# A change to a kernel

A Trainium2 kernel in raw Bass. Each change is traced through the code before it is run; then its result is given, and at the end why.

## The inputs

From the reference program:

~~~python
D_MODEL = 1024
BATCH = 1
SEQ = 512
DEPTH = 2
CTX_LEN = 256
GRID_W = 64
EPS = 1e-6
ROPE_BASE = 10000.0
Q_BLOCK = 128
f32 = jnp.float32
H_A = 4
DH_A = 64
DV_A = 2 * DH_A
A_W = H_A * DV_A
H_B = 4
DH_B = 128
B_W = H_B * DH_B
GDN_CHUNK = 64
CONV_K = 5
H_C = 8
DH_C = 128
WIN_R = 8
WIN_C = 16
MIX_ODD = H_C * DH_C
MIX_EVEN = A_W + B_W
EVEN_IN = 3 * A_W + 4 * B_W + 4 * H_B
EVEN_CUTS = [A_W, 2 * A_W, 3 * A_W, 3 * A_W + 3 * B_W, 3 * A_W + 4 * B_W]
FF_HIDDEN = ((8 * D_MODEL // 3 + 255) // 256) * 256
N_EVEN = (DEPTH + 1) // 2
N_ODD = DEPTH // 2
N_MIXERS = 3
PLE_DIM = 256
D_FF = 4 * D_MODEL
RMS_EPS = 1e-6
SC_WIDTH = 3
ATTN_HEAD_DIM = 128
ATTN_HEADS_PER_GROUP = D_MODEL // ATTN_HEAD_DIM
DILATED_PATTERNS = ((128, 1), (512, 4), (2048, 16))
N_ATTN_GROUPS = len(DILATED_PATTERNS)
ROPE_THETA = 500000.0
ROPE_DIM = ATTN_HEAD_DIM // 4
D_RNN = 1280
N_LRU_BLOCKS = 10
LRU_BLOCK = D_RNN // N_LRU_BLOCKS
LRU_CONV_WIDTH = 4
LRU_C = 8.0
_drawn_inputs = setup_inputs
def setup_inputs(seed=0):
    out = dict(first_inputs(seed))
    for name, value in second_inputs(seed + 1).items():
        if name != "x":
            out[name + "_2"] = value
    return out
def setup_inputs(seed=0):
    import zlib
    import numpy as np
    out = dict(_drawn_inputs(seed))
    spreads = {}
    factors = {'norm_mix': 7.424,
     'norm_ffn': 4.554,
     'diff_qk_gain': 8.0,
     'diff_lambda': 8.0,
     'diff_subln': 52.936,
     'gdn_norm': 8.0,
     'na_qk_gain': 8.0,
     'na_rpb': 64.0,
     'norm_ple_2': 200.0,
     'norm_mix_2': 7.492,
     'norm_mlp_2': 33.485,
     'p_2': 8.0,
     'attn_w_qkv_2': 3.185,
     'attn_w_o_2': 3.198,
     'ple_w_gate_2': 8.0,
     'ple_w_proj_2': 8.0}
    for name, (base, spread) in spreads.items():
        noise = np.random.default_rng([zlib.crc32(name.encode()), seed]).standard_normal(out[name].shape)
        drawn = base * np.exp(spread * noise) if base else spread * noise
        out[name] = __import__('jax').numpy.asarray(drawn.astype(out[name].dtype))
    for name, factor in factors.items():
        out[name] = (out[name] * factor).astype(out[name].dtype)
    return out
~~~

## The kernel

This version passes the check below. Parts that the changes do not touch are left out, as marked.

~~~python
from contextlib import ExitStack
import numpy as np
import concourse.bass as bass
from concourse import mybir
P = 128
D = 1024
KD = D // P
LAT, CTX = 512, 256
T = LAT + CTX
NT = T // P
HD = 128
FF = 2816
KF = FF // P
MLP = 4096
KM = MLP // P
GRID = 64
H_EVEN, H_ODD = 4, 8
EVEN_V, EVEN_B, EVEN_GATES = 1024, 1536, 3584
CONV, SCONV = 5, 3
OPS_STEPS = 9
LEVELS = 7
# ... lines 22 to 27 stand in the diff
LAM_INIT = 0.2
NRES = 4
RPB_R, RPB_C = 15, 31
RPB_PAD = 64
BW = 14 * GRID
F32 = mybir.dt.float32
I32 = mybir.dt.int32
ALU = mybir.AluOpType
ACT = mybir.ActivationFunctionType
AX = mybir.AxisListType.X
ds = bass.ds
def shape_constants():
    c = {}
    p = np.arange(P)
    c["ident"] = np.eye(P)
    c["ones"] = np.ones((P, P))
    c["sel32"] = (p[:, None] % 32 == np.arange(34)[None]) * 1.0
    c["half"] = (p[:, None] // 64 == p[None, :] // 64) * 1.0
    r = np.zeros((P, P))
    e = np.arange(0, P, 2)
    r[e + 1, e] = -1.0
    r[e, e + 1] = 1.0
    c["rotA"] = r
    c["upto"] = np.stack([p[:, None] <= p[None, :], p[:, None] >= p[None, :]], 1) * 1.0
    cols = np.arange(GRID)
    start = np.clip(cols - 8, 0, GRID - 16)
    ok = (cols[None] >= start[:, None]) & (cols[None] < start[:, None] + 16)
    c["near"] = np.tile(np.where(ok, 0.0, -BIGM), (2, 1))
    x = np.add.outer(np.arange(2 * NRES - 1) - 3, NRES * p).ravel()[None]
    ok = (x <= 4 * p[:, None]) & (x >= 4 * p[:, None] - 128)
    c["band"] = np.where(ok, 0.0, -BIGM)
    ok4 = p[None, :] <= p[:, None]
    ok16 = ok4 & ((p[:, None] - p[None, :]) % 4 == 0)
    c["dil"] = np.concatenate([np.where(ok4, 0.0, -BIGM), np.where(ok16, 0.0, -BIGM)], 1)
    inv = np.float32(10000.0) ** (-np.arange(16, dtype=np.float32) / np.float32(16))
    t = np.arange(LAT)
    row, col = (t // GRID).astype(np.float32), (t % GRID).astype(np.float32)
    ang = np.concatenate([row[:, None] * inv, col[:, None] * inv], 1)
    idx = (p % 64) // 2
    c["cosA"] = np.cos(ang)[:, idx].T
    c["sinA"] = np.sin(ang)[:, idx].T
    lev = []
    for b in range(LAST):
        w = 1 << b
        same = p[:, None] // (2 * w) == p[None, :] // (2 * w)
        low = same & (p[:, None] // w % 2 == 1) & (p[None, :] // w % 2 == 0)
        lev.append(np.stack([low.T, low], 1))
    c["levels"] = np.stack(lev, 1).reshape(P, LAST * 2 * P)
    invp = np.zeros((P, 1), np.float32)
    f = np.float32(500000.0) ** (np.float32(-2.0) * np.arange(16, dtype=np.float32) / np.float32(32))
    invp[:16, 0] = f
    invp[32:48, 0] = -f
    c["invp"] = invp
    return {k: np.ascontiguousarray(v.reshape(P, -1), np.float32) for k, v in c.items()}
def offsets(parts):
    at, out = 0, {}
    for name, width in parts:
        out[name] = (at, at + width)
        at += width
    return out, at
CONST_PARTS = [("ident", P), ("ones", P), ("sel32", 34), ("half", P), ("rotA", P), ("upto", 2 * P),
               ("near", GRID), ("dil", 2 * P), ("cosA", LAT), ("sinA", LAT),
               ("levels", LAST * 2 * P), ("invp", 1)]
COL_PARTS = [("norm_mix", 2 * KD), ("norm_ffn", 2 * KD), ("ada_b", 2 * 48), ("c", 2 * KD),
             ("diff_gain", 2), ("subln", 1), ("conv", CONV * 12), ("gdn_norm", 1), ("na_gain", 2),
             ("norm_mix_2", 2 * KD), ("norm_mlp_2", 2 * KD), ("norm_ple_2", 2 * KD),
             ("norm_final_2", KD), ("sconv", SCONV * KD)]
CONST_AT, CONST_N = offsets(CONST_PARTS)
COL_AT, COL_N = offsets(COL_PARTS)
CONST_FIRST = CONST_AT["half"][0]
MOD_FIRST, MOD_STEPS = 16, 5
LINEAR = [("even_qk", 2, 4), ("even_v", 1, 3), ("even_b", 4, 8),
          ("even_out", 2, 4), ("up0", 11, 0), ("down0", 6, 0), ("odd_v", 1, 6),
          ("near_qk", H_ODD // 2, 0), ("odd_out", 2, 4), ("up1", 11, 0), ("down1", 6, 0), ("sc_in", 6, 0),
          ("sc_out", 2, 4), ("mup0", 8, 0), ("mdown0", 8, 0), ("ple0", 2, 0), ("dil", 16, 8),
          ("dil_out", 2, 4), ("mup1", 8, 0), ("mdown1", 8, 0), ("ple1", 2, 0)]
FILLS, BUFS, _f, _b = {}, {}, 0, 0
for _name, _nf, _nb in LINEAR:
    FILLS[_name], BUFS[_name] = _f, _b
    _f, _b = _f + _nf, _b + _nb
# ... lines 108 to 128 left out
def views(nc, ctx):
# ... lines 130 to 138 left out
    psl = ctx.enter_context(nc.psum_tensor("ps_lin", [P, 2, 1024], F32))
# ... lines 140 to 157 left out
    m["levels"] = cut(const, CONST_AT["levels"][0], LAST, 2, P).bitcast(mybir.dt.uint32)
# ... lines 159 to 186 left out
    m["gL"], m["gX"], m["gY"] = (cut(h, i * 1536, 12, P) for i in range(3))
    m["gq"], m["gk"], m["gv"] = ([cut(t, i * T, T) for t in (x, big)] for i in range(3))
    m["kt"], m["gS"] = cut(big, 2304, NT, P), cut(big, 3072, 12, P)
# ... lines 190 to 226 left out
    for name, width in (("down0", T), ("down1", LAT)):
        m["DOWN"][name] = (m["HID"], width, m["STR"]["up" + name[-1]],
# ... lines 229 to 284 left out
def network(nc, a):
    with ExitStack() as ctx:
# ... lines 287 to 293 left out
        CYB, YCYB = ([v[:, u:u + 512] for u in (0, 512)] for v in (psl[:, 0, :], psl[:, 1, :]))
# ... lines 295 to 309 left out
        def _(sp):
# ... lines 311 to 419 left out
            def up_phase(l, prev):
                w = a["ffn_w_in"][l]
                strassen_fills(f"up{l}", prev,
# ... lines 423 to 543 left out
        def _(pe):
# ... lines 545 to 801 left out
            with pe.Fori(0, H_EVEN) as h:
# ... lines 803 to 815 left out
                def scores(i):
# ... lines 817 to 821 left out
                    for mp in range(2):
                        if i:
                            pe.wait_ge(s.d_exp, 12 * h + 2 * (i - 1) + mp + 1)
                        r = slice(64 * mp, 64 * mp + 64)
# ... lines 826 to 830 left out
                def turn(i):
# ... lines 832 to 835 left out
                    for b in range(0 if i < 4 else 4, NT):
                        c = slice(b * P, (b + 1) * P)
                        mm(psc[:, c], PR[z][:, c], m["DG"][:, z, :], start=True, stop=False)
                        last = mm(psc[:, c], PR[z + 1][:, c], m["DG"][:, z + 1, :], start=False, stop=True)
                    last.then_inc(s.d_turn, 1)
                scores(0)
                mod_slot(h, 1)
                for i in range(NT):
                    if i + 1 < NT:
                        scores(i + 1)
                    if i in (2, 4):
                        mod_slot(h, i // 2 + 1)
                    turn(i)
                pe.wait_ge(s.d_pt, 6 * h + 6)
                pe.wait_ge(s.d_v, h + 1)
                steps(psl[:, 0, 0:LAT], [(m["VH"][:, b, :], PT[:, b, 0:LAT]) for b in range(NT)])
                steps(psl[:, 0, LAT:T], [(m["VH"][:, 4 + b, :], m["PTC"][:, b, :]) for b in range(2)])\
                    .then_inc(s.d_pv, 1)
                def out_squares():
                    pe.wait_ge(s.d_osq, h + 1)
                    for u, v in parts(T):
                        last = mm(psc[:, u:v], ones, m["SQ"][:, 0, u:v], start=True, stop=True)
                    last.then_inc(s.d_oms, 1)
                later(h, 1, 1, between=out_squares)
                mod_slot(h, 4)
                pe.wait_ge(s.o_new, h + 1)
                later(h, 1, 0)
                mod_slot(h, 5)
            pe.wait_ge(s.mod_new, H_EVEN)
            gL, gX, gY, gS = (m[k] for k in ("gL", "gX", "gY", "gS"))
            for q in range(2):
                pe.wait_ge(buf_free[q], BUFS["even_out"])
            def over_tokens(places, rows):
                for ps, u, v in places:
                    last = mm(ps, ones, rows[:, u:v], start=True, stop=True)
                return last
            def delta_decay(n, d, places):
                pe.wait_ge(s.r_rb, 2 * n + d + 1)
                over_tokens(places, m["gD"][:, d * NT:(d + 1) * NT, :].rearrange("p a b -> p (a b)"))\
                    .then_inc(s.r_grow, 1)
            def delta_sums(n, j, places):
                pe.wait_ge(s.r_sq, 2 * n + j + 1)
                over_tokens(places, m["SQ"][:, j, :]).then_inc(s.r_ss, 1)
            def delta_out_sums(h, places):
                pe.wait_ge(s.r_osq, h + 1)
                over_tokens(places, m["SQ"][:, 0, :]).then_inc(s.r_oms, 1)
            def delta_head(h):
                gq, gk, gv, qg = (m[k][h % 2] for k in ("gq", "gk", "gv", "qg"))
                n = h + 1 if h + 1 < H_EVEN else None
                pe.wait_ge(s.r_norm, 2 * h + 2)
                if h:
                    pe.wait_ge(s.r_u_out, 12 * h)
                for t in range(NT):
                    c = slice(t * P, (t + 1) * P)
                    last = mm(psc[:, c], gk[:, c], gk[:, c], start=True, stop=True)
                last.then_inc(s.r_kk, 1)
                pe.wait_ge(s.r_diff, 2 * h + 2)
                pe.wait_ge(s.r_qe, 2 * h + 2)
                pe.wait_ge(s.r_conv, h + 1)
                if h:
                    pe.wait_ge(s.r_state, 12 * h)
                    pe.wait_ge(s.r_o, 12 * h)
                for t in range(NT):
                    last = pe.transpose(psl[:, 0, t * P:(t + 1) * P], gv[:, t * P:(t + 1) * P], ident)
                last.then_inc(s.r_vt, 1)
                if h:
                    delta_out_sums(h - 1, SIDE)
                for t in range(NT):
                    last = pe.transpose(psl[:, 1, t * P:(t + 1) * P], gk[:, t * P:(t + 1) * P], ident)
                last.then_inc(s.r_kt, 1)
                if h:
                    pe.wait_ge(s.r_oln, h)
                for t in range(NT):
                    c = slice(t * P, (t + 1) * P)
                    last = mm(psd[:, c], gk[:, c], gq[:, c], start=True, stop=True)
                last.then_inc(s.r_kq, 1)
                def products(e, g):
                    c = 3 * (e - 1) + g
                    if e == 1:
                        pe.wait_ge(s.r_l, 2 * h + (1 if g == 0 else 2))
                    pe.wait_ge(s.r_y, R_Y * h + (min(g + 1, 2) if e == 1 else 2 + c - 2))
                    if c >= 2:
                        pe.wait_ge(s.r_cy_out, R_CY * h + c - 1)
                    else:
# ... lines 920 to 926 stand in the diff
                    pe.wait_ge(s.r_cy_out, R_CY * h + c + 1)
                    pe.wait_ge(s.r_x, R_X * h + (min(g + 1, 2) if e == 1 else 2 + c - 2))
                    if c >= 2:
                        pe.wait_ge(s.r_y, R_Y * h + 2 + c - 1)
                    else:
# ... lines 932 to 966 stand in the diff
                    for g in range(3):
                        updates(e, g)
                    if n is not None and e == 2:
                        pe.wait_ge(s.r_kq_out, 2 * h + 2)
                        delta_sums(n, 0, SIDE)
                    if n is not None and e == 3:
                        pe.wait_ge(s.r_ln, 2 * n + 1)
                        delta_sums(n, 1, SIDE)
                    if n is not None and e == 4:
                        pe.wait_ge(s.r_ln, 2 * n + 2)
                        delta_decay(n, 0, SIDE)
                    if n is not None and e == 5:
                        pe.wait_ge(s.r_qe, 2 * n + 1)
                        delta_decay(n, 1, SIDE)
                for d in range(2):
                    pe.wait_ge(s.r_ops, OPS_STEPS * h + 4 + d)
                    pe.wait_ge(s.r_corner, 2 * h + d + 1)
                    for t in range(NT):
                        j = d * NT + t
                        last = mm(psl[:, d, t * P:(t + 1) * P], m["nwT"][:, j, :], gY[:, j, :], start=True, stop=True)
                    last.then_inc(s.r_w, 1)
                pe.wait_ge(s.r_ops, OPS_STEPS * (h + 1))
                pe.wait_ge(s.r_aqk, 2 * h + 2)
                for i in range(NT):
                    n = 12 * h + 2 * i
                    for d in range(2):
                        j = d * NT + TILES[d][i]
                        at = slice(d * 512, d * 512 + P)
                        if i == 0:
                            pe.wait_ge(s.r_w_out, 2 * h + d + 1)
                        else:
                            pe.wait_ge(s.r_state, n + d - 1)
                        last = mm(psc[:, at], gY[:, j, :], m["bv"][:, j, :], start=True, stop=(i == 0))
                        if i:
                            last = mm(psc[:, at], m["nwT"][:, j, :], m["gst"][:, d, :], start=False, stop=True)
                        last.then_inc(s.r_u, 1)
                    for d in range(2):
                        j = d * NT + TILES[d][i]
                        at = slice(d * 512, d * 512 + P)
                        pe.wait_ge(s.r_u_out, n + d + 1)
                        if i:
                            pe.wait_ge(s.r_o, n + d - 1)
                            mm(psl[:, d, 512:512 + P], m["gst"][:, d, :], qg[:, j, :], start=True, stop=False)
                        mm(psl[:, d, 512:512 + P], m["gu"][:, d, :], m["aqk"][:, j, :], start=(i == 0), stop=True)\
                            .then_inc(s.r_oT, 1)
                        mm(psl[:, d, 0:P], m["kg"][:, j, :], m["gu"][:, d, :], start=True, stop=True)\
                            .then_inc(s.r_kv, 1)
            for d in range(2):
                delta_decay(0, d, DECAY0[d])
            for j in range(2):
                delta_sums(0, j, SUMS0[j])
            for h in range(H_EVEN):
                delta_head(h)
            pe.wait_ge(s.r_u_out, 12 * H_EVEN)
            pe.wait_ge(s.r_state, 12 * H_EVEN)
            pe.wait_ge(s.r_o, 12 * H_EVEN)
            pe.wait_ge(s.o_new, 2 * H_EVEN - 1)
            begun("even_out", 0, 0, 2, T)
            delta_out_sums(H_EVEN - 1, whole(psc))
            begun("even_out", 0, 2, KD - 1, T)
            pe.wait_ge(s.o_new, 2 * H_EVEN)
            cols_phase("even_out", 2, T, O, ahead=1)
            square_sum("ffn0", T)
            strassen("up0", T, "ffn0")
            pe.wait_ge(s.up_new, KF)
            down_phase("down0")
            square_sum("mix1", T)
            values(BUFS["odd_v"], m["WV"], FILLS["odd_v"], norm_of="mix1")
            pe.wait_ge(s.v1_in, 32)
            values(BUFS["odd_v"] + 3, m["WV1"], width=2 * P)
            NPT, SB = m["NPT"], m["SB"]
            def raw_q(h, out):
                pe.wait_ge(ring_full[h % 2], 32 * (FILLS["near_qk"] + h // 2 + 1))
                steps(out, [(WC[h % 2][:, k, 0:P], H[:, k, 0:LAT]) for k in range(KD)]).then_inc(s.a_lin, 1)
            def raw_k(h, k0, k1):
                for k in range(k0, k1):
                    for u, v in parts(T):
                        last = mm(psd[:, u:v], WC[h % 2][:, k, P:2 * P], H[:, k, u:v], start=(k == 0), stop=(k == KD - 1))
                if k1 == KD:
                    last.then_inc(s.a_lin, 1)
# ... lines 1047 to 1165 left out
            def dil_scores(h, i):
# ... lines 1167 to 1169 left out
                r = slice(i * P, (i + 1) * P)
# ... lines 1171 to 1194 left out
            def dil_head(h, before):
                def slot(g):
                    n, e = base + 4 * h + g, ev + 4 * h + g
                    raw, ws, first = WC[g % 2], weights[g % 2], before is None and g == 0
                    def four(out, lhs, rhs, ready):
                        if g == 3:
                            for t in range(2):
                                c = slice(t * P, (t + 1) * P)
# ... lines 1203 to 1252 left out
                def v_tiles(par):
                    for t in (2 * par, 2 * par + 1):
                        tok = slice(t * P, (t + 1) * P)
# ... lines 1256 to 1301 left out
        def _(act):
# ... lines 1303 to 1440 left out
            gS, gD = m["gS"], m["gD"]
# ... lines 1442 to 1491 left out
            def delta_head(h):
# ... lines 1493 to 1504 left out
                for e in range(1, LEVELS):
                    for g in range(3 if e < LAST else 2):
                        c = 3 * (e - 1) + g
                        act.wait_ge(s.r_cy, R_CY * h + c + 1)
                        if e < LAST:
                            fn(four(gS, g), tiles(CYB[c % 2]), ACT.Copy).then_inc(s.r_cy_out, 1)
                        else:
                            lo, up = CORNER[g]
                            fn(half(gS, g)[up, :, lo], corners(CYB[c % 2][up, :]), ACT.Copy).then_inc(s.r_cy_out, 1)
                    if e == LAST:
                        for d in range(2):
                            lo, up = CORNER[d]
                            c = 3 * (LAST - 1) + d
                            act.wait_ge(s.r_ycy, R_CY * h + c + 1)
                            fn(half(m["gY"], d)[up, :, lo], corners(YCYB[c % 2][up, :]), ACT.Copy).then_inc(s.r_corner, 1)
# ... lines 1520 to 1596 left out
            def swiglu(l, width):
                _, _, ev, _ = STRASSEN[f"up{l}"]
# ... lines 1599 to 1601 left out
                strassen(f"up{l}", width, gate)
# ... lines 1603 to 1753 left out
            def dil_head(h, before):
# ... lines 1755 to 1764 left out
                for t in range(2):
                    c = slice(t * P, (t + 1) * P)
# ... lines 1767 to 1780 left out
        def _(dve):
# ... lines 1782 to 2105 left out
            def differences(n, d, places):
                dve.wait_ge(s.r_gh, n + 1)
                dve.wait_ge(s.r_grow, 2 * n + d + 1)
                for ps, u, v in places:
                    c = slice(d * NT + u // P, d * NT + v // P)
# ... lines 2111 to 2123 left out
            def delta_head(h):
                n = h + 1 if h + 1 < H_EVEN else None
                bh, gv = m["bh"][h % 2], m["gv"][h % 2]
                for d in range(2):
                    dve.wait_ge(s.r_kk, h + 1)
                    dve.wait_ge(s.r_decay, 2 * h + d + 1)
                    chain(tt(half(m["gL"], d), tiles(psc[:, 0:T]), half(gD, d), mul))
                    stt(half(m["gL"], d), half(m["gL"], d), -1.0, over_cols(bh[:, d * NT:(d + 1) * NT]), mul, mul)\
# ... lines 2132 to 2134 left out
                    dve.copy_predicated(half(m["gX"], d), over_tiles(m["levels"][:, 0, 1 - d, :]), half(m["gL"], d))\
                        .then_inc(s.r_x, 1)
                    dve.wait_ge(s.r_x, R_X * h + d + 1)
                    dve.transpose(half(m["gY"], d), half(m["gX"], d)).then_inc(s.r_y, 1)
# ... lines 2139 to 2141 left out
                for e in range(1, LEVELS):
                    if n is not None and e >= 5:
                        differences(n, e - 5, SIDE)
                    if 1 < e < LAST:
                        for g in range(3):
                            dve.wait_ge(s.r_y, R_Y * h + 2 + 3 * (e - 2) + g + 1)
                            dve.transpose(four(m["gX"], g), four(m["gY"], g)).then_inc(s.r_x, 1)
                    for g in range(3 if e < LAST else 0):
                        c = 3 * (e - 1) + g
                        dve.wait_ge(s.r_ycy, R_CY * h + c + 1)
                        dve.copy_predicated(by_pair(four(m["gY"], g)), level(e, g), by_pair(tiles(YCYB[c % 2])))\
                            .then_inc(s.r_y, 1)
                    if e == LAST - 1:
                        for d in range(2):
                            a, b = QUARTER[d]
                            dve.wait_ge(s.r_y, R_Y * h + 2 + 3 * (LAST - 1) - 1 + d)
                            dve.transpose(half(m["gX"], d)[b, :, a], half(m["gY"], d)[a, :, b]).then_inc(s.r_x, 1)
# ... lines 2159 to 2214 left out
            def swiglu(l, width):
                _, _, ev, _ = STRASSEN[f"up{l}"]
# ... lines 2217 to 2221 left out
                strassen(f"up{l}", width, lambda i, sl: (SQ[:, sl, 0:width], RS[:, sl, 0:width]), post,
# ... lines 2223 to 2490 left out
        def _(pool):
# ... lines 2492 to 2539 left out
            def eye(h):
                for d in range(2):
                    if h:
                        pool.wait_ge(s.r_ycy, R_CY * h - 1 + d)
                    else:
                        pool.wait_ge(s.r_kk, 1)
                    pool.tensor_copy(half(m["gX"], d), over_tiles(ident)).then_inc(s.r_eye, 1)
# ... lines 2547 to 2555 left out
            def decay_rows(n, h):
# ... lines 2557 to 2560 left out
                for d in range(2):
                    c = slice(d * NT, (d + 1) * NT)
# ... lines 2563 to 2688 left out
~~~

## The check

Each version is built for the chip and then run in the instruction-level simulator with its race detector on. The run must end, and the outputs must be finite and agree with the reference within bounds. A version can fail by a data race, a semaphore race, a deadlock, NaN or inf, wrong values, a read of memory that it has not written, or a refusal by the build. The simulator fills memory that was never written with NaN and refuses most reads of bytes that still belong to an earlier tile. The race detector takes semaphore waits and drains, with what follows from them, as order. Queue order serves between TensorE's matmuls and transposes, except in the row-tile case below; on another engine it does not order a compute instruction's write after an earlier compute instruction's read, whatever the distance. It also counts as data races, when nothing orders them, two engines on one PSUM bank and 32-partition quadrant, reads included; two matmuls from different row tiles of one tiling mode into one bank and quadrant; and two Pool instructions in which different Q7 cores both read or both write the same 16 partitions, the cores being counted from each operand's start partition. A wait on an engine's compute instruction covers its earlier compute instructions. Most reads of SBUF or PSUM bytes last written under another tensor's name are refused, padding included.

## Change 1, to the kernel above

~~~diff
--- before.py
+++ after.py
@@ -22,6 +22,7 @@
 LAST = LEVELS - 1
 R_CY, R_X, R_Y = 3 * (LAST - 1) + 2, 2 + 3 * (LAST - 2) + 2, 2 + 3 * (LAST - 1)
 QUARTER = [(slice(0, 32), slice(32, 64)), (slice(96, 128), slice(64, 96))]
+HALVES = [slice(0, 64), slice(64, 128)]
 CORNER = [(slice(64, 128), slice(0, 64)), (slice(0, 64), slice(64, 128))]
 BIGM = 1.0e30
 LN_EPS = 1e-6
@@ -920,7 +921,9 @@
                         pe.wait_ge(s.r_vt_out, h + 1)
                     for i in range(4):
                         j = 4 * g + i
-                        last = mm(CYB[c % 2][:, i * P:(i + 1) * P], gL[:, j, :], gY[:, j, :], start=True, stop=True)
+                        for r in HALVES:
+                            last = mm(CYB[c % 2][r, i * P + r.start:i * P + r.stop], gL[r, j, r], gY[r, j, r],
+                                      start=True, stop=True)
                     last.then_inc(s.r_cy, 1)
                 def updates(e, g):
                     c = 3 * (e - 1) + g
@@ -932,35 +935,39 @@
                         pe.wait_ge(s.r_kt_out, h + 1)
                     for i in range(4):
                         j = 4 * g + i
-                        last = mm(YCYB[c % 2][:, i * P:(i + 1) * P], gX[:, j, :], gS[:, j, :], start=True, stop=True)
+                        for r in HALVES:
+                            last = mm(YCYB[c % 2][r, i * P + r.start:i * P + r.stop], gX[r, j, r], gS[r, j, r],
+                                      start=True, stop=True)
                     last.then_inc(s.r_ycy, 1)
-                def last_products(d):
-                    lo, up = CORNER[d]
-                    c = 3 * (LAST - 1) + d
-                    pe.wait_ge(s.r_y, R_Y * h + 2 + 3 * (LAST - 1) - 1 + d)
-                    pe.wait_ge(s.r_cy_out, R_CY * h + c - 1)
+                def last_products():
+                    for d in range(2):
+                        c = 3 * (LAST - 1) + d
+                        pe.wait_ge(s.r_y, R_Y * h + 2 + 3 * (LAST - 1) - 1 + d)
+                        pe.wait_ge(s.r_cy_out, R_CY * h + c - 1)
                     for t in range(NT):
-                        j = d * NT + t
-                        last = mm(CYB[c % 2][up, t * 64:(t + 1) * 64], gL[lo, j, up], gY[lo, j, lo],
-                                  start=True, stop=True)
-                    last.then_inc(s.r_cy, 1)
-                def last_updates(d):
-                    lo, up = CORNER[d]
-                    c = 3 * (LAST - 1) + d
-                    pe.wait_ge(s.r_cy_out, R_CY * h + c + 1)
-                    pe.wait_ge(s.r_x, R_X * (h + 1) - 1 + d)
-                    pe.wait_ge(s.r_y, R_Y * h + 2 + c - 1)
+                        for d in range(2):
+                            (lo, up), j = CORNER[d], d * NT + t
+                            last = mm(CYB[(LAST - 1 + d) % 2][up, t * 64:(t + 1) * 64], gL[lo, j, up], gY[lo, j, lo],
+                                      start=True, stop=True)
+                            if t == NT - 1:
+                                last.then_inc(s.r_cy, 1)
+                def last_updates():
+                    for d in range(2):
+                        c = 3 * (LAST - 1) + d
+                        pe.wait_ge(s.r_cy_out, R_CY * h + c + 1)
+                        pe.wait_ge(s.r_x, R_X * (h + 1) - 1 + d)
+                        pe.wait_ge(s.r_y, R_Y * h + 2 + min(c, 3 * (LAST - 1) + 1) - 1)
                     for t in range(NT):
-                        j = d * NT + t
-                        last = mm(YCYB[c % 2][up, t * 64:(t + 1) * 64], gX[up, j, up], gS[up, j, lo],
-                                  start=True, stop=True)
-                    last.then_inc(s.r_ycy, 1)
+                        for d in range(2):
+                            (lo, up), j = CORNER[d], d * NT + t
+                            last = mm(YCYB[(LAST - 1 + d) % 2][up, t * 64:(t + 1) * 64], gX[up, j, up], gS[up, j, lo],
+                                      start=True, stop=True)
+                            if t == NT - 1:
+                                last.then_inc(s.r_ycy, 1)
                 for e in range(1, LEVELS):
                     if e == LAST:
-                        for d in range(2):
-                            last_products(d)
-                        for d in range(2):
-                            last_updates(d)
+                        last_products()
+                        last_updates()
                         continue
                     for g in range(3):
                         products(e, g)
~~~

### Trace

**Step 1, the hunks.**
- Hunk 1: a new constant `HALVES = [slice(0,64), slice(64,128)]`.
- Hunk 2a (`products`): each 128x128x128 matmul into `CYB[c % 2]` becomes two 64-row, 64-column matmuls on the diagonal blocks of `gL` and `gY`. `r_cy` still rises by 1 per call.
- Hunk 2b (`updates`, third hunk's top): the same split for `YCYB[c % 2]` from `gX` and `gS`; `r_ycy` by 1.
- Hunk 2c (`last_products`): both directions in one function, waits first, matmuls alternating d inside t, `r_cy` at t = 5 for each d.
- Hunk 2d (`last_updates`): the same, with `min(c, 3*(LAST-1)+1)` in the `r_y` wait.
- Hunk 2e: the calls at `e == LAST` become two.

**Step 2, is the algebra kept?**
LEVELS = 7, LAST = 6, so `products` runs e = 1..5. The mask of level e has blocks of 2w = 2^(e+1), which is 4 at e = 1, 16 at e = 3 and 64 at e = 5. `gX` starts as identity plus a level-0 part. `gY` is its transpose and, before level 6, grows only through `copy_predicated(... level(e, g) ...)`. Until level 6 both are block diagonal in 64s. The diagonal block of gL^T gY is then gL[r,r]^T gY[r,r], exactly the new operands. The diagonal block of gX^T gS likewise needs only gX[r,r] and gS[r,r]. Off-diagonal results were dropped by the mask. No value is lost.

**Step 3, shapes and placement.**
For i = 3, r = 64:128, the output columns are 448:512 of a 512-column fp32 view, inside one 2 KiB bank. The output has 64 partitions from 64; operands are `[64, 64]`. Partitions start at 0 or 64, legal tile positions, and lhsT and rhs share their start. The passing last level already used such 64-row fp32 matmuls.

**Step 4, do row tiles meet in a bank and quadrant?**
In `products` and `updates`, row tile 0 writes quadrants 0-1 and row tile 64 writes quadrants 2-3. The Trainium skill's PSUM page makes the conflict one of bank and quadrant, so neighbouring halves stay apart. `first_mm` also clears bits only in the written quadrants; every group is a single matmul, so no partial sum can be lost.

The last level crosses: CORNER[0] has lo = 64:128, up = 0:64, so row tile 64 writes quadrants 0-1; d = 1 does the reverse. In level 5, c = 12, 13, 14 use CYB 0, 1, 0, with row tile 0 in quadrants 0-1. Can d = 0 (c = 15, CYB[1]) meet c = 13? `pe.wait_ge(s.r_cy_out, R_CY * h + c - 1)` asks 17h + 14, meaning ACT has copied c = 13 after `r_cy` reached 17h + 14. For d = 1 (c = 16, CYB[0]) the wait is 17h + 15, covering c = 14. The increment sits on the last matmul and matmuls complete in program order, so the other row tile's work is covered. Those crossings are closed by the semaphore.

Inside `last_products`, alternation puts d = 0 in CYB[(5+0)%2 = 1] and d = 1 in CYB[0]: different banks. These equal the old c % 2 for 15 and 16. `last_updates` uses rows `up` and outputs `up`, the same pairing as `updates`, and YCYB[1] and YCYB[0].

**Step 5, counts and cycles at the last level.**
`r_y` per head: 2 transposes plus 15 predicated copies = 17. `last_products` asks 17h + 16 and 17h + 17, both produced by updates up to c = 14, already issued. `r_cy_out` 15 needs only `products(5,2)`. No wait depends on a matmul behind it. `last_updates` asks `r_cy_out` 16, 17; ACT's loop over g = 0, 1 needs only `r_cy` 16, 17. `r_x` asks 16h + 15 and 16h + 16, from the quarter transposes at e = 5, which need `r_y` 16 and 17. The min gives 15 and 16, leaving 16 and 17 as before. The DVE's `differences(n, 1)` at e = 6 needs `r_grow`, sent after e = 5. No deadlock appears.

**Step 6, increments.**
At t = 5, d = 0 increments, then d = 1, in the old order. ACT may read CYB[1] while the d = 1 matmul writes CYB[0]: separate banks. For YCYB the same holds. `eye` of the next head waits `R_CY * h - 1 + d`, thus 17(h-1) + 16 + d: exactly the direction's update, whose `gX` half is no longer read. One more place is the full-array `r_w` matmul after this: `r_corner` and the earlier `r_cy_out` waits cover all four banks it can touch.

**Step 7, who wrote the bytes now skipped?**
ACT still copies `tiles(CYB[c % 2])` whole, and DVE reads `tiles(YCYB[c % 2])` whole. The off-diagonal 64-blocks hold older data. Are they ever unwritten? Transposes `r_vt` and `r_kt` fill columns 0:768 of `psl[:, 0]` and `psl[:, 1]`. Columns 768:1024 belong to CYB[1] and YCYB[1], tiles 2 and 3, and head 0 has no printed writer for them. If nothing wrote them, ACT would read unwritten bytes at c = 1.

**Step 8, evidence for columns 768:1024.**
The linear phases before the delta heads use the same `psl`. `("even_v", 1, 3)` spends 3 buffers on NT = 6 token tiles; A_W = 512, so two 512-column tiles per buffer would fill 1024 columns. Three alternating buffers would cover both halves of `psl`. The function `values` lies in lines left out, so this is inference from counts, not a closed fact. Under it, the stale data is finite and under the same tensor name. No printed line shows an unwritten read.

**Step 9, where does stale data go?**
It reaches only off-diagonal `gS`, which `gS[r, j, r]` never reads at e < 6. At e = 6, the corner `half(gS, g)[up, :, lo]` is rewritten first, then read as `gS[up, j, lo]`. In YCYB the predicate leaves it unselected. Reads of stale bytes follow `r_cy` or `r_ycy`, which cover older TensorE writes. Values stay right.

**Step 10, weighing.**
Algebra, buffer parity, quadrants and counts all hold. The riskiest new access is ACT's whole-tile copy of CYB[1] columns 768:1024 in head 0, resting on the unseen even-value phase; the riskiest ordering, the row-tile crossing at level 6, is closed by `pe.wait_ge(s.r_cy_out, R_CY * h + c - 1)`. The forecast is a pass, with an unwritten read or NaN as the residual risk.

Verdict before the run: it passes the check (chance of passing: 77 in 100).

### Result

The version read memory that it had not written, or went out of bounds.

~~~text
RuntimeError: Attempt to read data for psum tensor ps_lin (id: 1) accessed memory that's partially uninitialized
~~~

## Trying a fix

Step 7 found it: in head 0 the whole-tile copies at c = 1 read off-diagonal blocks of columns 768:1024, and `ps_lin` is the message's tensor. Step 8's cover is likely absent. One full-width product and update there supplies the bytes; later calls stay split.

~~~diff
--- before.py
+++ after.py
@@ -922,5 +922,5 @@
                     for i in range(4):
                         j = 4 * g + i
-                        for r in HALVES:
+                        for r in [slice(0, P)] if h == 0 and c == 1 else HALVES:
                             last = mm(CYB[c % 2][r, i * P + r.start:i * P + r.stop], gL[r, j, r], gY[r, j, r],
                                       start=True, stop=True)
@@ -936,5 +936,5 @@
                     for i in range(4):
                         j = 4 * g + i
-                        for r in HALVES:
+                        for r in [slice(0, P)] if h == 0 and c == 1 else HALVES:
                             last = mm(YCYB[c % 2][r, i * P + r.start:i * P + r.stop], gX[r, j, r], gS[r, j, r],
                                       start=True, stop=True)
~~~

The first use of `CYB[1]` and `YCYB[1]` now writes all 512 columns on all partitions before ACT and DVE read them. Banks 0 are already filled by the transposes. The operands are those of the passing kernel, and each call still increments once. Later unused blocks stay finite. The risks are a row-tile race that the unwritten read hid, and a left-out reader; both look small. Chance of passing: 86 in 100.

The patched version passed the check.

The pass confirms that the unwritten bytes lay behind the two c = 1 calls of head 0; that nothing left out had written them was a guess, now borne out. Neither hunk was run alone, and the patched version was not run on a chip. The patch only quiets the check, since in the printed code the blocks read are never used. It gives up the split in those two calls. Narrowing the ACT and DVE operands is another place to mend.

## Why change 1 failed

The deciding rule, no read of unwritten PSUM, comes from the checker; a mask on the result does not shrink the operand that is read. Before the change the full 128x128 products wrote every block. In the printed code the skipped blocks reach no result: `gS[r, j, r]` passes over them and the corner is rewritten before its use. So only the checker objects; no chip run shows it.

The trace in hindsight. Step 7 asked the right question, and Step 8 excused the answer. It turned `("even_v", 1, 3)`, whose last number advances the count `BUFS`, into a claim about PSUM columns, and assumed that such phases fill both halves of `psl`. Nothing printed says so.

The printed writers of `psl` before the first product point the other way. The attention head writes `psl[:, 0, 0:LAT]` and `psl[:, 0, LAT:T]`, and the transposes write six tiles; none goes past column 768. With no writer shown, the suspicion should have stayed open and carried the forecast. Step 8's "No printed line shows an unwritten read" set the burden the wrong way round.

Step 9 settles values only; the checker judges the read itself. Steps 4 and 5, on row tiles and counts, hold.

To carry over. When a matmul is narrowed to the useful blocks of a PSUM tile, list every reader that still takes the whole tile, and name an earlier writer for each skipped block, partitions as well as columns, on the first trip. That the skipped values are masked or never used does not satisfy the check.
